# A change to a kernel

A Trainium2 kernel in raw Bass. Each change is traced through the code before it is run; then its result is given, and at the end why.

## The inputs

From the reference program:

~~~python
D_MODEL = 1024
BATCH = 1
SEQ = 512
DEPTH = 1
CTX_LEN = 256
GRID_W = 64
CHUNK = 64
N_DIR = 2
GLA_HEADS = 4
GLA_DK = 64
GLA_DV = 128
GLA_RANK = 16
GLA_TAU = 16.0
GLA_QK = GLA_HEADS * GLA_DK
GLA_V = GLA_HEADS * GLA_DV
GDN_HEADS = 4
GDN_DK = 128
GDN_DV = 128
GDN_QK = GDN_HEADS * GDN_DK
GDN_V = GDN_HEADS * GDN_DV
CONV_K = 3
CONV_CH = 2 * GDN_QK + GDN_V
EPS = 1e-6
SPLIT_SIZES = (GLA_QK, GLA_QK, GLA_V, GLA_V, N_DIR * GLA_RANK,
               GDN_QK, GDN_QK, GDN_V, GDN_V, N_DIR * GDN_HEADS, N_DIR * GDN_HEADS,
               2 * D_MODEL)
D_IN = sum(SPLIT_SIZES)
DEPTH_2 = 2
HEAD_DIM = 64
NSA_HEADS = 4
NSA_KV_HEADS = 1
CMP_LEN = 32
CMP_STRIDE = 16
CMP_HIDDEN = 128
SEL_BLOCK = 64
SEL_TOP = 16
NSA_WINDOW = 512
MLA_HEADS = 4
MLA_Q_RANK = 256
MLA_KV_RANK = 128
MLA_NOPE = 64
MLA_ROPE = 32
MLA_V = 64
ROPE_THETA = 10000.0
SWA_HEADS = 8
SWA_KV_HEADS = 1
SWA_WINDOW = 128
REL_BUCKETS = 32
REL_MAX_DIST = 512
N_BIAS_HEADS = NSA_HEADS + SWA_HEADS
NEG = -1e30
def setup_inputs(seed=0):
    out = dict(first_inputs(seed))
    for name, value in second_inputs(seed + 1).items():
        if name != "x":
            out[name + "_2"] = value
    return out
def setup_inputs(seed=0):
    import zlib
    import numpy as np
    out = dict(_drawn_inputs(seed))
    spreads = {}
    factors = {'c_ctx': 2.693,
     'gla_ub': 5.999,
     'gla_onorm': 4.464,
     'gdn_onorm': 4.427,
     'b_gate': 4.251,
     'mla_q_norm_2': 3.016,
     'swa_sinks_2': 6.147}
    for name, (base, spread) in spreads.items():
        noise = np.random.default_rng([zlib.crc32(name.encode()), seed]).standard_normal(out[name].shape)
        drawn = base * np.exp(spread * noise) if base else spread * noise
        out[name] = __import__('jax').numpy.asarray(drawn.astype(out[name].dtype))
    for name, factor in factors.items():
        out[name] = (out[name] * factor).astype(out[name].dtype)
    return out
~~~

## The kernel

This version passes the check below. Parts that the changes do not touch are left out, as marked.

~~~python
import itertools
import numpy as np
import concourse.bass as bass
from concourse import mybir
F32 = mybir.dt.float32
ACT = mybir.ActivationFunctionType
ALU = mybir.AluOpType
AX = mybir.AxisListType
EPS = 1e-6
# ... lines 10 to 17 stand in the diff
    def __call__(self, *name):
        self.n += 1
# ... lines 20 to 25 left out
    def mark(self, *name):
        self.at[name] = self.n
# ... lines 28 to 32 left out
        self.go, self.sem, self.count, self.seen = eng, sem, count, {}
    def wait_ge(self, sem, value):
        if value > self.seen.get(sem, 0):
            self.seen[sem] = value
            self.go.wait_ge(sem, value)
# ... lines 38 to 44 left out
        self.banks, self.k, self.ring, self.of, self.before, self.emptied = banks, 0, list(range(8)), {}, {}, {}
    def begin(self):
        self.k, self.ring, self.now = 0, list(range(8)), {}
    def take(self, t, *name, bank=None):
        b = bank
        if b is None:
            b = self.ring[self.k % len(self.ring)]
            self.k += 1
        if b in self.now:
            for sem, value in self.emptied.get(self.now[b], ()):
                t.wait_ge(sem, value)
        self.now[b] = name
        self.of[name] = b
        return self.banks[b]
    def __getitem__(self, name):
        return self.banks[self.of.get(name, 0)]
    def empty(self, sem, count, *name):
        self.emptied[name] = self.emptied.get(name, ()) + ((sem, count.n),)
def program(nc, I, out):
    nc_allow = nc.allow_non_contiguous_dma(reason="small strided loads")
    nc_allow.__enter__()
    sv, sa, sg, st = (nc.alloc_semaphore(f"{e}_finished") for e in ("vector", "scalar", "gpsimd", "tensor"))
    nv, na, ng, nt = Count(), Count(), Count(), Count()
# ... lines 68 to 78 left out
    TOT = 53184
    AR = nc.alloc_sbuf_tensor("AR", [128, TOT], F32)
# ... lines 81 to 86 left out
    ps = Banks([nc.alloc_psum_tensor(f"P{i}", [128, 512], F32) for i in range(8)])
    def mm(t, o, l, r, s, p):
        return t.matmul(o, l, r, start=s, stop=p, skip_group_check=True)
# ... lines 90 to 92 left out
    wl = []
# ... lines 94 to 99 left out
        for src, t, n in wl[k]:
# ... lines 101 to 105 left out
        return sum(len(src) if isinstance(src, list) else 1 for src, t, n in wl[k])
    def weights(t, k):
        t.wait_ge(s_ring[ring_slot(k)], 16 * sum(wparts(i) for i in range(k + 1) if ring_slot(i) == ring_slot(k)))
        return wviews(k)
# ... lines 110 to 112 left out
        for d, (src, t, n) in zip(wviews(k), wl[k]):
# ... lines 114 to 132 left out
    W2 = len(wl)
    for l in range(2):
        w2 = I["w_in_2"][l].rearrange("(t p) n -> p t n", p=128)
        wo2 = I["w_out_2"][l].rearrange("(t p) n -> p t n", p=128)
        def cols(*parts):
            return ([w2[:, :, c:c + n] for c, n in parts], 8, sum(n for _, n in parts))
        wl.append([cols((N_Q, 256), (384, 64), (512, 64), (256, 128))])
        wl.append([cols((448, 64), (576, 64), (N_G, 12), (S_KV + 64, 64)), cols((S_KV, 64))])
# ... lines 141 to 151 stand in the diff
    ident = cst[:, C_ID:C_ID + 128]
    sel = cst[:, C_SEL:C_SEL + 2]
    tri = [cst[:, C_TRI + 128 * n:C_TRI + 128 * n + 128] for n in range(2)]
    ones = cst[:, C_ONES:C_ONES + 128]
    blk = cst[:, C_BLK:C_BLK + 128]
    level = [[cst[:, C_LVL + 64 * (6 * n + i):C_LVL + 64 * (6 * n + i) + 64] for i in range(6)] for n in range(2)]
    nstrict, incl = ([cst[:, c + 64 * n:c + 64 * n + 64] for n in range(2)] for c in (C_NST, C_INC))
    eye = cst[:, C_EYE:C_EYE + 64]
    ropc = cst[:, C_ROPE:C_ROPE + 64]
    rops = cst[:, C_ROPE + 64:C_ROPE + 128]
# ... lines 162 to 167 stand in the diff
    gt_bc = sb(1024)
    keep0 = top[0]
    stage, stage2 = sb(128), sb(128)
    ROWS = [("bmod", I["b_mod"][0].rearrange("(a p) -> a p", p=128), 24),
            ("norm_g", I["norm_g"][0].rearrange("(a p) -> a p", p=128), 8),
            ("ub", I["gla_ub"][0].rearrange("n (a p) -> (n a) p", p=128), 4),
# ... lines 174 to 180 left out
    for name, _, k in ROWS:
        R[name] = nrows
        nrows += k
    def vc(name, k=0, w=1):
        return vec[:, R[name] + k:R[name] + k + w]
# ... lines 186 to 207 left out
    def setup_s(s):
        s.go.dma_start(cinv[:, :, 0], I["c"][0].rearrange("(p t) -> p t", t=8)).then_inc(s_c, 16)
        s.go.dma_start(cinv[:, :, 1], I["c_ctx"].rearrange("(p t) -> p t", t=8)).then_inc(s_c, 16)
        s.go.dma_start(cst[:, 0:C_TRI], I["consts"][:, 0:C_TRI]).then_inc(s_cst, 16)
        for i in range(4):
            s.go.dma_start(xsv[:, 2 + i, :], I["x"][0, 128 * i:128 * i + 128, :]).then_inc(s_x[2 + i], 16)
        for i in range(2):
            s.go.dma_start(xsv[:, i, :], I["ctx"][0, 128 * i:128 * i + 128, :]).then_inc(s_x[i], 16)
# ... lines 216 to 218 left out
        s.go.dma_start(cst[:, C_TRI:], I["consts"][:, C_TRI:]).then_inc(s_cst2, 16)
# ... lines 220 to 225 left out
    def setup_t(t):
# ... lines 227 to 230 left out
        t.go.transpose(p[:, 128:236], stage2[0:108, 0:128], ident[0:108, 0:108]).then_inc(st, nt("vec"))
        t.wait_ge(s_rl, 16)
        p = ps.take(t, "rl")
        t.go.transpose(p[0:32, 0:12], rl[0:12, 0:32], ident[0:12, 0:12]).then_inc(st, nt("rl"))
# ... lines 235 to 252 left out
        for a in range(4):
            t.wait_ge(sv, nv["xn", 2 + a])
# ... lines 255 to 261 left out
        t.wait_ge(sv, nv["xn", 1])
# ... lines 263 to 272 left out
    def rsq_v(v, o, x, scale, *name):
        v.do.tensor_scalar(o, x, scale, EPS, ALU.mult, ALU.add).then_inc(sv, nv("rsq", *name))
        v.wait_ge(sg, ng[("rsq",) + name])
    def rsq_g(g, o, *name):
        g.wait_ge(sv, nv[("rsq",) + name])
        g.do.tensor_tensor(o, o, mhalf_c[0:o.shape[0], :].to_broadcast([o.shape[0], o.shape[1]]), ALU.pow).then_inc(sg, ng("rsq", *name))
    def setup_v(v):
# ... lines 280 to 292 left out
        v.do.tensor_scalar(vc("bgate", 0, 16), vc("bgate", 0, 16), 0.5, None, ALU.mult).then_inc(sv, nv())
        v.do.scalar_tensor_tensor(out=bg, in0=vc("bmod", 8, 8), scalar=1.0, in1=vc("norm_g", 0, 8), op0=ALU.add, op1=ALU.mult).then_inc(sv, nv())
# ... lines 295 to 298 left out
        def turned(k):
# ... lines 300 to 307 left out
            if k < 2:
                v.do.tensor_tensor(B_, pmv, bm, ALU.add).then_inc(sv, nv("modAB", k))
            else:
                v.do.tensor_tensor(A_, pmv, g_, ALU.mult).then_inc(sv, nv())
                v.do.tensor_tensor(A_, A_, bg_, ALU.add).then_inc(sv, nv("modAB", k))
# ... lines 313 to 315 left out
        for i in range(2, 6):
            v.do.tensor_scalar(xsv[:, i, :], xsv[:, i, :], rstd[:, i:i + 1], None, ALU.mult).then_inc(sv, nv("xn", i))
        v.wait_ge(sa, na["squares", 1])
        rsq_v(v, rstd[:, 0:2], ss[:, 0:2], 1.0 / 1024, "ctx")
        for i in range(2):
            v.do.tensor_scalar(xsv[:, i, :], xsv[:, i, :], rstd[:, i:i + 1], None, ALU.mult).then_inc(sv, nv("xn", i))
# ... lines 322 to 329 left out
        for k in range(4):
            turned(k)
            for m in range(4 * (k - 2), 4 * (k - 1), 2):
                if k >= 2:
                    v.do.tensor_scalar(hT[:, m, :], hT[:, m, :], modA[:, m:m + 1], modB[:, m:m + 1], ALU.mult, ALU.add).then_inc(sv, nv("hT", m))
        for m in range(0, 8, 2):
            v.do.tensor_scalar(hC[:, m, :], hC[:, m, :], modA[:, 8 + m:9 + m], modB[:, 8 + m:9 + m], ALU.mult, ALU.add).then_inc(sv, nv("hC", m))
        nv.mark("at", "setup")
    def setup_a(a):
        for name, ap, k in ROWS:
            a.go.dma_start(stage[R[name]:R[name] + k, 0:128], ap).then_inc(s_rows, 16)
        a.go.dma_start(stage2[0:108, 0:128], I["gdn_conv"][0].rearrange("a b (m p) -> (a b m) p", p=128)).then_inc(s_rows, 16)
        a.go.dma_start(rl[0:12, :], I["rel_bias_2"]).then_inc(s_rl, 16)
        a.go.dma_start(oh[0:33, 0:640], I["onehot"][:, 0:640]).then_inc(s_oh, 16)
        a.go.dma_start(oh[0:33, 640:1280], I["onehot"][:, 1024:1664]).then_inc(s_oh, 16)
# ... lines 345 to 430 left out
    def gla_s(s):
        s.wait_ge(sg, ng["up0"])
        for n in range(2):
            s.go.dma_start(up[16 * n:16 * n + 16, 256 * n:256 * n + 256], I["gla_up"][0, n]).then_inc(s_up, 16)
        meet(s, "setup")
        s.go.dma_start(tabs[:, 0:8], I["gdn_a_log"][0:1].rearrange("a n h -> a (n h)").to_broadcast([128, 8])).then_inc(s_tabs, 16)
        s.go.dma_start(tabs[:, 8:16], I["gdn_dt_bias"][0:1].rearrange("a n h -> a (n h)").to_broadcast([128, 8])).then_inc(s_tabs, 16)
# ... lines 438 to 469 left out
        ps.ring = [0, 1, 2, 3]
# ... lines 471 to 484 left out
        ps.ring = list(range(8))
# ... lines 486 to 563 left out
        for hp in range(2):
# ... lines 565 to 589 left out
        v.do.scalar_tensor_tensor(out=U[:, qs, :], in0=U[:, qs, :], scalar=0.0, in1=E[:, qs, :], op0=ALU.min, op1=ALU.subtract).then_inc(sv, nv())
# ... lines 591 to 689 left out
        a_.do.activation(u2, u, ACT.Abs, bias=0.0, scale=1.0).then_inc(sa, na())
        a_.do.activation(u2, u2, ACT.Exp, bias=0.0, scale=-1.0).then_inc(sa, na())
# ... lines 692 to 694 left out
        a_.do.activation(E, U, ACT.Abs, bias=0.0, scale=1.0).then_inc(sa, na())
        a_.do.activation(E, E, ACT.Exp, bias=0.0, scale=-1.0).then_inc(sa, na())
        a_.do.activation(u2, u2, ACT.Ln, bias=one_c, scale=1.0).then_inc(sa, na("a_log"))
        a_.do.activation(E, E, ACT.Ln, bias=one_c, scale=1.0).then_inc(sa, na("softplus"))
        for hp in range(2):
# ... lines 700 to 924 left out
        for k, (xv, sc) in enumerate(segs):
# ... lines 926 to 949 left out
    S = [D(512).rearrange("p (h d) -> p h d", h=4) for n in range(2)]
# ... lines 951 to 1173 left out
    def delta_v(v):
# ... lines 1175 to 1182 left out
        v.do.scalar_tensor_tensor(out=nbe, in0=eg, scalar=-1.0, in1=be, op0=ALU.mult, op1=ALU.mult).then_inc(sv, nv())
        ps.empty(sv, nv, "gam")
        for a in TILES:
            v.wait_ge(st, nt["kk", a])
            kv = ps["kk", a].rearrange("p (b s j) -> p b s j", b=4, s=2)
# ... lines 1188 to 1299 left out
    def delta_a(a_):
        meet(a_, "conv")
        a_.wait_ge(sv, nv["gam"])
        a_.do.activation(eg, gam, ACT.Exp, bias=0.0, scale=1.0).then_inc(sa, na("eg"))
        a_.wait_ge(sv, nv["ed"])
        a_.do.activation(ed, ed, ACT.Exp, bias=0.0, scale=1.0).then_inc(sa, na("ed"))
        a_.wait_ge(st, nt["gam"])
        a_.wait_ge(sv, nv["be"])
        for c in range(2):
            src = ps["gam",][:, 256 + 48 * c:304 + 48 * c].rearrange("p (a n h) -> p a n h", a=6, n=2)
            for n in range(2):
                a_.do.activation(decd[:, n, :, :, c], src[:, :, n, :], ACT.Exp, bias=0.0, scale=1.0).then_inc(sa, na("dec"))
# ... lines 1312 to 1346 left out
        def late(what, m):
            if what == "mga":
# ... lines 1349 to 1351 left out
                a_.do.activation(sgm[:, m % 2, :], ps["mga", m][:, :], ACT.Tanh, bias=vc("bgate", m), scale=0.5).then_inc(sa, na("mga", m))
# ... lines 1353 to 1355 left out
    def delta_g(g):
# ... lines 1357 to 1364 left out
        def lower(n, k_):
# ... lines 1366 to 1370 left out
            g.do.tensor_tensor(b4(m), b4(m), mask4(eye), ALU.add).then_inc(sg, ng("a", n, k_))
# ... lines 1372 to 1496 left out
    def gate_b(a, m):
        a.wait_ge(st, nt["mgb", m])
        a.do.activation(sgb[:, m, :], ps["mgb", m][:, :], ACT.Tanh, bias=vc("bgate", 8 + m), scale=0.5).then_inc(sa, na("mgb", m))
# ... lines 1500 to 1505 left out
    def merge_v(v):
        meet(v, "yb")
        for m in range(8):
            v.wait_ge(sa, na["mgb", m])
            v.wait_ge(st, nt["pb", m])
            v.do.scalar_tensor_tensor(out=gpart[:, m % 2, :], in0=sgb[:, m, :], scalar=1.0, in1=ps["pb", m][:, :],
                                      op0=ALU.add, op1=ALU.mult).then_inc(sv, nv("pb", m))
            ps.empty(sv, nv, "pb", m)
            v.do.tensor_tensor(merged[:, m, :], merged[:, m, :], gpart[:, m % 2, :], ALU.add).then_inc(sv, nv())
# ... lines 1515 to 1518 left out
    XR = AR[:, gap_hi:gap_hi + 4096].rearrange("p (a n) -> p a n", a=4)
# ... lines 1520 to 1522 left out
    xn = AR[:, keep0 + 4096:keep0 + 8192].rearrange("p (a n) -> p a n", a=4)
    nsm = cst[:, C_LVL:C_LVL + 4]
# ... lines 1525 to 1528 left out
    hT2 = Tw(4096).rearrange("p (t n) -> p t n", t=8)
# ... lines 1530 to 1534 left out
        return bass.AP(tensor=brow_d.tensor, offset=640 * h + first, ap=[[1, 128], [1, n]])
# ... lines 1536 to 1539 left out
    def wo_s(s):
        meet(s, "merge")
        for a in range(4):
            s.go.dma_start(XR[:, a, :], I["x"][0, 128 * a:128 * a + 128, :]).then_inc(s_xr, 16)
        s.go.dma_start(fg, I["final_g"].rearrange("(a n) -> a n", a=1).to_broadcast([128, 1024])).then_inc(s_fg, 16)
        for k in range(13):
            h, first, n, _ = bias_of(k)
# ... lines 1547 to 1566 left out
    def wo_v(v):
# ... lines 1568 to 1570 left out
        for a in range(4):
            for j in range(2):
                v.wait_ge(st, nt["wo", a, j])
                if a:
                    v.wait_ge(sa, na["xn", a - 1])
# ... lines 1576 to 1578 left out
                v.do.tensor_tensor(xv, xv, tmp[:, 0:512], ALU.add).then_inc(sv, nv("x1", a))
            v.wait_ge(sa, na["x1", a])
            rsq_v(v, s4[:, a:a + 1], s4[:, a:a + 1], 1.0 / 1024, "x1", a)
            v.do.scalar_tensor_tensor(out=XR[:, a, :], in0=XR[:, a, :], scalar=s4[:, a:a + 1], in1=fg, op0=ALU.mult, op1=ALU.mult).then_inc(sv, nv("x2", a))
            norm_row_v(v, a, 0)
        for k in range(13):
            n, dst = bias_of(k)[2:]
            v.wait_ge(st, nt["bias", k])
            src = ps["bias", k][:, 0:n]
            v.do.tensor_copy(dst, src if k < 5 else src.rearrange("p (b j) -> p b j", b=2)).then_inc(sv, nv("bias"))
            ps.empty(sv, nv, "bias", k)
    def wo_a(a_):
        meet(a_, "merge")
        for a in range(4):
            a_.wait_ge(sv, nv["x1", a])
            a_.do.activation(tmp, XR[:, a, :], ACT.Square, bias=0.0, scale=1.0, accum_out=s4[:, a:a + 1]).then_inc(sa, na())
# ... lines 1595 to 1598 left out
    def wo_g(g):
        meet(g, "merge")
        for a in range(4):
            rsq_g(g, s4[:, a:a + 1], "x1", a)
            rsq_g(g, nsm[:, a:a + 1], "row", 0, a)
    def norm_row_a(a_, a, junk_):
        a_.do.activation(junk_, XR[:, a, :], ACT.Square, bias=0.0, scale=1.0, accum_out=nsm[:, a:a + 1]).then_inc(sa, na())
    def norm_row_v(v, a, l):
        v.wait_ge(sa, na["xn", a] if l == 0 else na["xn2", a])
        rsq_v(v, nsm[:, a:a + 1], nsm[:, a:a + 1], 1.0 / 1024, "row", l, a)
        v.do.tensor_scalar(xn[:, a, :], XR[:, a, :], nsm[:, a:a + 1], None, ALU.mult).then_inc(sv, nv("xrow", l))
    L = Space(*two_mark, gap_hi)
    sm = L(64)
    pe_st, peT, sinks = L(128), L(32), L(8)
    pst = L(1024)
    qT = L(1024).rearrange("p (a n) -> p a n", a=2)
    KS, KW, SK = L(512), L(512), L(516)
    SKb = SK.rearrange("p (b j) -> p b j", b=4)
    SQ = L(2048).rearrange("p (a n) -> p a n", a=4)
    VN_ = L(816).rearrange("p (a n) -> p a n", a=4)
    KVm = L(2048).rearrange("p (a n) -> p a n", a=4)
    QM = L(2048).rearrange("p (h n) -> p h n", h=4)
    KM = L(2048).rearrange("p (h n) -> p h n", h=4)
    KC, VC = L(64), L(256).rearrange("p (h d) -> p h d", h=4)
    gt_ = L(48).rearrange("p (a k) -> p a k", a=4)
    Pc, PcT = L(128).rearrange("p (h c) -> p h c", h=4), L(128)
    lm = (L.a, L.b)
# ... lines 1626 to 1633 stand in the diff
    QBh = QB.rearrange("p a (h k) -> p a h k", h=4)
    At = Space(*lm, gap_hi)
    NJP, NJT, NJD, NJS = 4, 2, 3, 8
    PT_at = At.b
    PT = [[At(512) for _ in range(2)] for _ in range(NJT)]
    assert At.b == PT_at + 1024 * NJT
    PB = [[At(512) for _ in range(2)] for _ in range(NJP)]
    DG = [[At(128) for _ in range(2)] for _ in range(NJD)]
# ... lines 1642 to 1649 stand in the diff
        w0 = W2 + 11 * l
        meet(s, f"layer{l}")
        s.go.dma_start(pe_st[0:32, :], I["cmp_pos_2"][l].rearrange("k (t s) d -> (k t) (s d)", s=2)).then_inc(s_pe, 16)
        s.go.dma_start(sinks, I["swa_sinks_2"][l:l + 1, :].to_broadcast([128, 8])).then_inc(s_sk, 16)
        s.go.dma_start(pst, I["norm_post_2"][l:l + 1, :].to_broadcast([128, 1024])).then_inc(s_pst, 16)
        for k in range(w0 + (2 if l == 0 else 3), w0 + 11):
# ... lines 1656 to 1659 left out
        else:
            for a in range(4):
                s.wait_ge(sv, nv["y", l, a])
                s.go.dma_start(out[0, 128 * a:128 * a + 128, :], XR[:, a, :]).then_inc(s_out, 16)
            s.wait_ge(s_out, 64)
    def pT(t, p, w, c, m, name):
        for t8 in range(8):
            x = mm(t.go, p[0:m, :], w[:, t8, c:c + m], hT2[:, t8, :], t8 == 0, t8 == 7)
        x.then_inc(st, nt(*name))
# ... lines 1669 to 1672 left out
    def two_t(t, l):
        w0 = W2 + 11 * l
        nt.mark("at", f"layer{l}")
        meet(t, f"layer{l}")
        for m in range(8):
            p = ps.take(t, "h2", l, m)
            for a in range(4):
                x = t.go.transpose(p[:, 128 * a:128 * a + 128], xn[:, a, 128 * m:128 * m + 128], ident)
            x.then_inc(st, nt("h2", l, m))
        t.wait_ge(s_pe, 16 * (l + 1))
        p = ps.take(t, "pe", l)
        t.go.transpose(p[:, 0:32], pe_st[0:32, :], ident[0:32, 0:32]).then_inc(st, nt("pe", l))
        t.wait_ge(sv, nv["h2", l])
        t.wait_ge(sa, na["h2", l])
        w, = weights(t, w0)
# ... lines 1688 to 1706 left out
        nt.mark("weights", w0 + 2)
        w, = weights(t, w0 + 3)
        for a in range(4):
            p = ps.take(t, "sq", l, a)
# ... lines 1711 to 1729 stand in the diff
            p = ps.take(t, "ct", l, k)
# ... lines 1731 to 1737 stand in the diff
            for k in range(2):
                x = mm(t.go, p[:, 0:384], cqT[:, k, 128 * a:128 * a + 128], wq[:, k, :], k == 0, k == 1)
# ... lines 1740 to 1746 stand in the diff
            p = ps.take(t, "qm", l, h)
            for a in range(4):
                x = t.go.transpose(p[0:96, 128 * a:128 * a + 128], QBh[:, a, h, :], ident)
            x.then_inc(st, nt("qm", l, h))
            p = ps.take(t, "km", l, h)
            for a in range(4):
                x = t.go.transpose(p[0:64, 128 * a:128 * a + 128], KVm[:, a, 128 * h:128 * h + 64], ident)
            x.then_inc(st, nt("km", l, h))
        t.wait_ge(sv, nv["rk", l])
        p = ps.take(t, "kr", l)
# ... lines 1757 to 1769 stand in the diff
        for m in range(1, 8, 2):
            v.wait_ge(st, nt["h2", l, m])
# ... lines 1772 to 1778 stand in the diff
            for r1 in (0, 64):
                v.do.tensor_copy(dst[r1:r1 + 64, :], ps["ksw", l][r0:r0 + 64, :]).then_inc(sv, nv())
# ... lines 1781 to 1787 left out
        for r1 in (0, 64):
            v.do.tensor_copy(SKb[r1:r1 + 64, :, 1:129], ps["sk", l][0:64, :].rearrange("p (b j) -> p b j", b=4)).then_inc(sv, nv())
        ps.empty(sv, nv, "sk", l)
        v.wait_ge(s_sk, 16 * (l + 1))
        v.do.tensor_scalar(bias_c[:, :, 128:129], sinks.unsqueeze(2), -1.0, None, ALU.mult).then_inc(sv, nv())
# ... lines 1793 to 1797 left out
        v.do.tensor_scalar(gt_, gt_, 0.5, 0.5, ALU.mult, ALU.add).then_inc(sv, nv())
        v.do.tensor_scalar(gt_[:, 0, 0:12:3], gt_[:, 0, 0:12:3], rowok, None, ALU.mult).then_inc(sv, nv())
        v.do.tensor_scalar(sm[:, 8:12], sm[:, 8:12], 0.5, None, ALU.mult).then_inc(sv, nv())
        rsq_v(v, sm[:, 8:16], sm[:, 8:16], 1.0 / 128, "mla", l)
        for a in range(4):
# ... lines 1803 to 1821 stand in the diff
                    v.do.tensor_scalar(KC[r1:r1 + 64, r1 // 2:r1 // 2 + 31], ps["c", l, 0][0:64, 0:31], 0.5, None, ALU.mult).then_inc(sv, nv())
            else:
# ... lines 1824 to 1848 stand in the diff
            return x.rearrange("p (a k) -> p a k", a=4).unsqueeze(2).to_broadcast([128, 4, nh, 16])
        r = [rp[:, k, 0:64 * nh].rearrange("p (a h k) -> p a h k", a=4, h=nh) for k in range(4)]
# ... lines 1851 to 1855 left out
        v.do.tensor_tensor(x2, r[2], r[3], ALU.add).then_inc(sv, nv())
    def two_a(a_, l):
        na.mark("at", f"layer{l}")
        meet(a_, f"layer{l}")
        for m in range(0, 8, 2):
            a_.wait_ge(st, nt["h2", l, m])
            a_.do.activation(hT2[:, m, :], ps["h2", l, m][:, :], ACT.Copy, bias=0.0, scale=vc("pre", 8 * l + m)).then_inc(sa, na("h2", l))
# ... lines 1863 to 1867 left out
        a_.wait_ge(st, nt["kvc", l])
        for kv in range(2):
            r0 = 64 * kv
            a_.do.activation(KC2[kv][0:64, :], ps["kvc", l][r0:r0 + 64, :], ACT.Copy, bias=0.0, scale=1.0).then_inc(sa, na())
            a_.do.activation(KC2[kv][64:128, 0:511], ps["kvc", l][r0:r0 + 64, 1:512], ACT.Copy, bias=0.0, scale=1.0).then_inc(sa, na("kvc", l))
        ps.empty(sa, na, "kvc", l)
        a_.wait_ge(sv, nv["vn2", l])
        a_.do.activation(gt_, VN_[:, :, 128:140], ACT.Tanh, bias=0.0, scale=0.5).then_inc(sa, na("gates", l))
# ... lines 1876 to 1881 left out
        for a in range(4):
            a_.wait_ge(st, nt["sq", l, a])
            a_.do.activation(SQ[:, a, :], ps["sq", l, a][:, :], ACT.Copy, bias=0.0, scale=-0.125).then_inc(sa, na())
# ... lines 1885 to 1893 stand in the diff
            ps.empty(sa, na, "qb", l, a)
# ... lines 1895 to 1900 stand in the diff
            ps.empty(sa, na, "qm", l, h)
# ... lines 1902 to 1916 stand in the diff
    JOBS = []
    for qb in range(4):
        JOBS += [(qb, *x) for x in (("slc", 0), ("win", 0), ("swa", 0), ("slc", 1), ("win", 1), ("swa", 1),
                                    ("mla", 0), ("swa", 2), ("mla", 1), ("swa", 3))]
# ... lines 1921 to 1926 stand in the diff
            return (0, 1, 129, [1]) if qb == 0 else (qb - 1, 2, 257, [0, 129])
# ... lines 1928 to 1941 left out
    def ends(j):
# ... lines 1943 to 1956 stand in the diff
                    c = 129 * k0 + at[0] if qb == 0 else 129 * k0 + 1
                    c = c - 1 if qb == 0 else c
                    a_, b_ = SQ[r, a, q], SK[r, c:c + nk]
                else:
# ... lines 1961 to 1967 stand in the diff
        def turn(j):
            qb, kind, a = JOBS[j]
# ... lines 1970 to 1982 stand in the diff
            k0, nb, nk, at = keys_of(qb, kind)
            k, c = place(kind, a)
            if kind == ("slc", "swa")[k] and a == 0:
                ps.take(t, "o", l, qb, k, bank=6 + k)
            o = ps["o", l, qb, k]
            for e in range(2):
                t.wait_ge(sv, nv["pT", l, j, e]) if by_vector(j, e) else t.wait_ge(sa, na["pT", l, j, e])
            for b in range(nb):
                for e in range(2):
# ... lines 1992 to 1996 left out
                    x = mm(t.go, o[64 * e:64 * e + 64, c], vv, PT[j % NJT][e][:, 128 * b:128 * b + 128],
                           b == 0 and kind != "win", b == nb - 1)
            x.then_inc(st, nt("pv", l, j))
        def product_cmp(qb, a):
            t.wait_ge(sv, nv["pcT", l, qb])
# ... lines 2002 to 2009 stand in the diff
            if qb < 4 and at == 0:
# ... lines 2011 to 2017 left out
        w0 = W2 + 11 * l
# ... lines 2019 to 2030 left out
    def out_of_psum(e_, sem, count, write, l, j, e):
        qb, kind, a = JOBS[j]
        w_ = 128 * keys_of(qb, kind)[1]
        e_.wait_ge(st, nt["pT", l, j, e])
        if j >= NJT:
            e_.wait_ge(st, nt["pv", l, j - NJT])
        write(PT[j % NJT][e][:, 0:w_], ps["pT", l, j, e][:, 0:w_]).then_inc(sem, count("pT", l, j, e))
        ps.empty(sem, count, "pT", l, j, e)
    def attn_v(v, l):
        meet(v, f"qkv{l}")
        def least(j):
            qb, kind, a = JOBS[j]
            k0, nb, nk, at = keys_of(qb, kind)
            for e in range(2):
                v.wait_ge(st, nt["s", l, j, e])
                if j >= NJP:
                    v.wait_ge(st, nt["pT", l, j - NJP, e])
                v.do.tensor_tensor_reduce(PB[j % NJP][e][:, 0:nk], ps["s", l, j, e][:, 0:nk], bias_for(qb, kind, 2 * a + e, nk), 1.0, 3e38,
                                          ALU.add, ALU.min, mn[:, j % NJS, e:e + 1]).then_inc(sv, nv("min", l, j, e))
# ... lines 2050 to 2053 left out
        def least_cmp(qb):
            nc = 8 * qb + 7
            v.wait_ge(st, nt["scc", l, qb])
            if qb:
                v.wait_ge(st, nt["pcT", l, qb - 1])
            pv = ps["scc", l, qb][:, 0:128].rearrange("p (h c) -> p h c", h=4)[:, :, 0:nc]
            v.do.tensor_tensor(Pc[:, :, 0:nc], pv, bias_cmp(qb, nc), ALU.add).then_inc(sv, nv())
            ps.empty(sv, nv, "scc", l, qb)
            v.do.tensor_reduce(mnc, Pc[:, :, 0:nc], AX.X, ALU.min).then_inc(sv, nv("minc", l, qb))
        def norm_cmp(qb):
            v.wait_ge(sa, na["pc", l, qb])
            v.do.tensor_reduce(suc, Pc[:, :, 0:8 * qb + 7], AX.X, ALU.add).then_inc(sv, nv())
            v.do.reciprocal(suc, suc).then_inc(sv, nv())
            v.do.tensor_tensor(suc, suc, gt_[:, qb, 0:12:3], ALU.mult).then_inc(sv, nv("rc2", l, qb))
        def out_cmp(qb):
            v.wait_ge(st, nt["pcT", l, qb])
            if qb:
                v.wait_ge(st, nt["pvc", l, qb - 1])
            v.do.tensor_copy(PcT, ps["pcT", l, qb][:, 0:128]).then_inc(sv, nv("pcT", l, qb))
            ps.empty(sv, nv, "pcT", l, qb)
        def gated(qb, k):
            v.wait_ge(st, nt["pv", l, PER * qb + 8 + k])
            if k == 0:
                v.wait_ge(st, nt["pvc", l, qb])
            q = slice(128 * qb, 128 * qb + 128)
# ... lines 2079 to 2085 stand in the diff
                        out_of_psum(v, sv, nv, v.do.tensor_copy, l, i - TURN, e)
            qb, at = divmod(i, PER)
# ... lines 2088 to 2100 left out
        for a in range(4):
# ... lines 2102 to 2105 left out
            v.do.tensor_tensor(sm[:, 16 + a:17 + a], sm[:, 2 * a:2 * a + 1], sm[:, 2 * a + 1:2 * a + 2], ALU.add).then_inc(sv, nv())
            rsq_v(v, sm[:, 16 + a:17 + a], sm[:, 16 + a:17 + a], 1.0 / 4096, "y", l, a)
            v.do.tensor_scalar(sm[:, 16 + a:17 + a], sm[:, 16 + a:17 + a], 0.5, None, ALU.mult).then_inc(sv, nv())
            for j in range(2):
# ... lines 2110 to 2112 left out
                v.do.tensor_tensor(xv, xv, OB[j], ALU.add).then_inc(sv, nv("y", l, a))
            if l == 0:
                norm_row_v(v, a, 1)
    def attn_a(a_, l):
# ... lines 2117 to 2125 left out
                a_.do.activation(P, P, ACT.Exp, bias=mn[:, j % NJS, e:e + 1], scale=-1.0, accum_out=su[:, j % NJS, e:e + 1]).then_inc(sa, na("p", l, j, e))
        def expo_cmp(qb):
# ... lines 2128 to 2133 stand in the diff
                    if not by_vector(i - TURN, e):
# ... lines 2135 to 2140 stand in the diff
        for a in range(4):
            for j in range(2):
# ... lines 2143 to 2149 left out
    def attn_g(g, l):
        def diagonal(j):
            qb, kind, a = JOBS[j]
            g.wait_ge(sv, nv["r", l, j])
            if j >= NJD:
                g.wait_ge(st, nt["pT", l, j - NJD, 1])
# ... lines 2156 to 2163 left out
        for i in range(NJ):
            qb, at = divmod(i, PER)
            nc = 8 * qb + 7
            if at == 0:
                g.wait_ge(sv, nv["minc", l, qb])
                g.do.tensor_tensor(Pc[:, :, 0:nc], Pc[:, :, 0:nc], mnc.unsqueeze(2).to_broadcast([128, 4, nc]), ALU.subtract).then_inc(sg, ng("subc", l, qb))
            if at == CMP_SUM + 1:
                g.wait_ge(sv, nv["rc2", l, qb])
                g.do.tensor_tensor(Pc[:, :, 0:nc], Pc[:, :, 0:nc], suc.unsqueeze(2).to_broadcast([128, 4, nc]), ALU.mult).then_inc(sg, ng("pc", l, qb))
# ... lines 2173 to 2207 left out
    with nc.Block() as block:
        @block.tensor
        def _(eng):
            run(tensor, eng, st, nt)
        @block.vector
        def _(eng):
            run(vector, eng, sv, nv)
        @block.scalar
        def _(eng):
            run(scalar, eng, sa, na)
        @block.gpsimd
        def _(eng):
            run(gpsimd, eng, sg, ng)
        @block.sync
        def _(eng):
# ... lines 2223 to 2228 left out
def constants():
# ... lines 2230 to 2246 left out
    pos = np.arange(512, dtype=np.float32)
    inv = (np.float32(10000.0) ** (-np.arange(16, dtype=np.float32) / np.float32(16))).astype(np.float32)
    ang = (pos[:, None] * inv[None, :]).reshape(4, 128, 16).transpose(1, 0, 2).reshape(128, 64)
    c[:, C_ROPE:C_ROPE + 64] = np.cos(ang)
    c[:, C_ROPE + 64:C_ROPE + 128] = np.sin(ang)
# ... lines 2252 to 2257 stand in the diff
    for k, far in ((0, 512), (1, 128)):
        ok = (dist >= 0) & (dist < far)
        b = np.where(ok, t5_bucket(dist), 32)
# ... lines 2261 to 2280 left out
~~~

## The check

Each version is built for the chip and then run in the instruction-level simulator with its race detector on. The run must end, and the outputs must be finite and agree with the reference within bounds. A version can fail by a data race, a semaphore race, a deadlock, NaN or inf, wrong values, a read of memory that it has not written, or a refusal by the build. The simulator fills memory that was never written with NaN and refuses most reads of bytes that still belong to an earlier tile.

## Change 1, to the kernel above

~~~diff
--- before.py
+++ after.py
@@ -10,8 +10,8 @@
 NEG = -1e30
 AQ, AK, AV, AG, ALR, BQ, BK, BV, BG, BB, MG = 0, 256, 512, 1024, 1536, 1568, 2080, 2592, 3104, 3616, 3632
 N_Q, N_KV, N_G, M_CQ, M_CKV, M_KR, S_Q, S_KV, ZC = 0, 256, 640, 652, 908, 1036, 1068, 1580, 1708
-C_ID, C_SEL, C_TRI, C_ONES, C_BLK, C_LVL, C_NST, C_INC, C_EYE, C_ROPE, C_OK, C_REV, C_HEAD = 0, 128, 130, 386, 514, 642, 1410, 1538, 1666, 1730, 1858, 1859, 1987
-C_N = 1991
+C_ID, C_SEL, C_TRI, C_ONES, C_BLK, C_LVL, C_NST, C_INC, C_EYE, C_ROPE, C_OK, C_REV, C_HEAD, C_FOLD = 0, 128, 130, 386, 514, 642, 1410, 1538, 1666, 1730, 1858, 1859, 1987, 1991
+C_N = 2023
 class Count:
     def __init__(self):
         self.n, self.at, self.final = 0, {}, False
@@ -141,11 +141,11 @@
         wl.append([cols((M_CQ, 416))])
         wl.append([cols((S_Q, 512))])
         for kv in range(2):
-            wl.append([(I["cmp_w1_2"][l, kv].rearrange("(t p) n -> p t n", p=128), 16, 128),
-                       (I["cmp_w2_2"][l, kv].rearrange("p (a n) -> p a n", a=1), 1, 64)])
+            wl.append([(I["cmp_w1_2"][l, kv].rearrange("(t p) n -> p t n", p=128), 16, 128)])
         wl.append([(I["mla_w_uq_2"][l].rearrange("(t p) n -> p t n", p=128), 2, 384),
-                   (I["mla_w_ukv_2"][l].rearrange("(t p) n -> p t n", p=128), 1, 512)])
-        wl += [[cols((ZC + 512 * j, 512))] for j in range(2)]
+                   (I["mla_w_ukv_2"][l].rearrange("(t p) n -> p t n", p=128), 1, 512),
+                   (I["cmp_w2_2"][l].rearrange("k p n -> p k n"), 2, 64)])
+        wl += [[cols((ZC + 512 - 512 * j, 512))] for j in range(2)]
         wl += [[(wo2[:, :, 512 * j:512 * j + 512], 8, 512)] for j in range(2)]
     csv = sb(256).rearrange("p (t j) -> p t j", j=32)
     cst = sb(C_N)
@@ -162,6 +162,7 @@
     rowok = cst[:, C_OK:C_OK + 1]
     rev = cst[:, C_REV:C_REV + 128]
     head = cst[:, C_HEAD:C_HEAD + 4]
+    fold = cst[:, C_FOLD:C_FOLD + 32]
     eps_c, one_c, zero_c, mhalf_c = sb(1), sb(1), sb(1), sb(1)
     vec = sb(76)
     cvec = sb(108)
@@ -1626,8 +1627,9 @@
     KC2 = [L(512), L(512)]
     QB = L(1536).rearrange("p (a n) -> p a n", a=4)
     rp = L(1024).rearrange("p (k n) -> p k n", k=4)
-    HS, HS4 = L(32), L(128).rearrange("p (h c) -> p h c", h=4)
-    RC = L(512)[:, 0:496].rearrange("p (t c) -> p t c", t=16)
+    HS, HS4 = [L(32), L(32)], L(128).rearrange("p (h c) -> p h c", h=4)
+    RC = [L(512).rearrange("p (t c) -> p t c", t=16) for _ in range(2)]
+    HP = [L(128), L(128)]
     MC = xnf[:, 0:1664].rearrange("p (a n) -> p a n", a=4)
     cqT = xnf[:, 1664:2688].rearrange("p (a n) -> p a n", a=2)
     ckT = xnf[:, 2688:3200]
@@ -1642,8 +1644,7 @@
     mn, su = (At(2 * NJS).rearrange("p (j e) -> p j e", e=2) for _ in range(2))
     mnc, suc = At(4), At(4)
     MJ = AR[:, PT_at:PT_at + 1024]
-    MXT = hT2
-    SZ = AR[:, keep0 + 4096:keep0 + 8192].rearrange("p (m n) -> p m n", m=8)
+    SZ = MXT = AR[:, keep0 + 4096:keep0 + 8192].rearrange("p (m n) -> p m n", m=8)
     OB = [gt_bc[:, 0:512], gt_bc[:, 512:1024]]
     s_pe, s_sk, s_pst, s_out = landing("cmp_pos"), landing("sinks"), landing("norm_post"), landing("out")
     def two_s(s, l):
@@ -1711,19 +1712,13 @@
             pT(t, p, w, 128 * a, 128, ("sq", l, a))
         nt.mark("weights", w0 + 3)
         for kv in range(2):
-            w1, wc2 = weights(t, w0 + 4 + kv)
-            t.wait_ge(sv, nv["rc", l, kv])
-            p = ps.take(t, "hs", l, kv)
-            for k in range(16):
-                x = mm(t.go, p[:, 0:31], w1[:, k, :], RC[:, k, :], k == 0, k == 15)
-            x.then_inc(st, nt("hs", l, kv))
-            t.wait_ge(sv, nv["hs", l, kv])
-            p = ps.take(t, "c", l, kv)
-            if kv == 0:
-                x = mm(t.go, p[0:64, 0:31], wc2[:, 0, :], HS[:, 0:31], True, True)
-            else:
-                x = mm(t.go, p[:, 0:64], HS4.rearrange("p h c -> p (h c)"), wc2[:, 0, :], True, True)
-            x.then_inc(st, nt("c", l, kv))
+            w1, = weights(t, w0 + 4 + kv)
+            t.wait_ge(sg, ng["rc", l, kv])
+            p = ps.take(t, "hp", l, kv)
+            for k in range(4):
+                for q in range(4):
+                    x = mm(t.go, p[32 * q:32 * q + 32, 0:128], RC[kv][:, 4 * k + q, :], w1[:, 4 * k + q, :], k == 0, k == 3)
+            x.then_inc(st, nt("hp", l, kv))
             nt.mark("weights", w0 + 4 + kv)
         t.wait_ge(sv, nv["mcn", l])
         for k in range(3):
@@ -1731,7 +1726,11 @@
             for a in range(4):
                 x = t.go.transpose(p[:, 128 * a:128 * a + 128], MC[:, a, 128 * k:128 * k + 128], ident)
             x.then_inc(st, nt("ct", l, k))
-        wq, wkv = weights(t, w0 + 6)
+        for kv in range(2):
+            t.wait_ge(sv, nv["hp", l, kv])
+            p = ps.take(t, "hs", l, kv)
+            mm(t.go, p[:, 0:32], HP[kv], fold, True, True).then_inc(st, nt("hs", l, kv))
+        wq, wkv, wc2 = weights(t, w0 + 6)
         t.wait_ge(sv, nv["ct", l, 2])
         for a in range(4):
             p = ps.take(t, "qb", l, a)
@@ -1740,7 +1739,17 @@
             x.then_inc(st, nt("qb", l, a))
             p = ps.take(t, "kvm", l, a)
             mm(t.go, p[:, :], ckT[:, 128 * a:128 * a + 128], wkv[:, 0, :], True, True).then_inc(st, nt("kvm", l, a))
+        for kv in range(2):
+            t.wait_ge(sv, nv["hs", l, kv])
+            p = ps.take(t, "c", l, kv)
+            if kv == 0:
+                x = mm(t.go, p[0:64, 0:31], wc2[:, kv, :], HS[0][:, 0:31], True, True)
+            else:
+                x = mm(t.go, p[:, 0:64], HS4.rearrange("p h c -> p (h c)"), wc2[:, kv, :], True, True)
+            x.then_inc(st, nt("c", l, kv))
         nt.mark("weights", w0 + 6)
+        for i in range(8):
+            out_gate(t, l, 7, i)
         t.wait_ge(sv, nv["rq", l])
         t.wait_ge(sa, na["kvm", l, 3])
         for h in range(4):
@@ -1757,13 +1766,27 @@
         for a in range(4):
             x = t.go.transpose(p[0:32, 128 * a:128 * a + 128], MC[:, a, 384:416], ident)
         x.then_inc(st, nt("kr", l))
-        for j in range(2):
-            w, = weights(t, w0 + 7 + j)
-            for m in range(4 * j, 4 * j + 4):
-                p = ps.take(t, "sz", l, m)
-                pT(t, p, w, 128 * (m % 4), 128, ("sz", l, m))
-            nt.mark("weights", w0 + 7 + j)
         nt.mark("at", f"qkv{l}")
+        for i in range(8):
+            out_gate(t, l, 6, i)
+    def out_gate(t, l, m, i, bank=None):
+        k = W2 + 11 * l + 8 - m // 4
+        w, = weights(t, k)
+        if i == 0:
+            ps.take(t, "sz", l, m, bank=bank)
+        x = mm(t.go, ps["sz", l, m][:, :], w[:, i, 128 * (m % 4):128 * (m % 4) + 128], hT2[:, i, :], i == 0, i == 7)
+        if i == 7:
+            x.then_inc(st, nt("sz", l, m))
+            if m in (4, 3):
+                nt.mark("weights", k)
+    def out_gate_v(v, l, m):
+        z = SZ[:, m, :]
+        v.wait_ge(sa, na["sz", l, m])
+        v.do.scalar_tensor_tensor(out=z, in0=z, scalar=1.0, in1=ps["sz", l, m][:, :], op0=ALU.add, op1=ALU.mult).then_inc(sv, nv())
+        ps.empty(sv, nv, "sz", l, m)
+    def out_gate_a(a_, l, m):
+        a_.wait_ge(st, nt["sz", l, m])
+        a_.do.activation(SZ[:, m, :], ps["sz", l, m][:, :], ACT.Tanh, bias=0.0, scale=0.5).then_inc(sa, na("sz", l, m))
     def two_v(v, l):
         nv.mark("at", f"layer{l}")
         meet(v, f"layer{l}")
@@ -1772,7 +1795,7 @@
             v.do.tensor_scalar(hT2[:, m, :], ps["h2", l, m][:, :], vc("pre", 8 * l + m), None, ALU.mult).then_inc(sv, nv("h2", l))
             ps.empty(sv, nv, "h2", l, m)
         v.wait_ge(st, nt["pe", l])
-        v.do.tensor_copy(peT, ps["pe", l][:, 0:32]).then_inc(sv, nv())
+        v.do.tensor_copy(peT, ps["pe", l][:, 0:32]).then_inc(sv, nv("peT", l))
         ps.empty(sv, nv, "pe", l)
         v.wait_ge(st, nt["ksw", l])
         for dst, r0 in ((KS, 0), (KW, 64)):
@@ -1803,19 +1826,24 @@
             v.do.tensor_scalar(MC[:, a, 0:256], MC[:, a, 0:256], sm[:, 8 + a:9 + a], None, ALU.mult).then_inc(sv, nv())
             v.do.tensor_scalar(MC[:, a, 256:384], MC[:, a, 256:384], sm[:, 12 + a:13 + a], None, ALU.mult).then_inc(sv, nv("mcn", l))
         for kv in range(2):
-            src = bass.AP(tensor=KC2[kv].tensor, offset=KC2[kv].offset, ap=[list(KC2[kv].ap[0]), [2, 16], [16, 31]])
-            v.wait_ge(sa, na["kvc", l])
-            if kv:
-                v.wait_ge(st, nt["hs", l, 0])
-            v.do.tensor_tensor(RC, src, peT[:, 16 * kv:16 * kv + 16].unsqueeze(2).to_broadcast([128, 16, 31]), ALU.add).then_inc(sv, nv("rc", l, kv))
+            v.wait_ge(st, nt["hp", l, kv])
+            v.do.tensor_copy(HP[kv], ps["hp", l, kv][:, 0:128]).then_inc(sv, nv("hp", l, kv))
+            ps.empty(sv, nv, "hp", l, kv)
+        for k in range(3):
+            g = vc("qn", 2 * l + k) if k < 2 else vc("kvn", l)
+            v.wait_ge(st, nt["ct", l, k])
+            v.do.tensor_scalar(cqT[:, k, :] if k < 2 else ckT, ps["ct", l, k][:, :], g, None, ALU.mult).then_inc(sv, nv("ct", l, k))
+            ps.empty(sv, nv, "ct", l, k)
+        for kv in range(2):
             v.wait_ge(sa, na["hs", l, kv])
             hs = ps["hs", l, kv][:, 0:31]
             if kv == 0:
-                v.do.scalar_tensor_tensor(out=HS[:, 0:31], in0=HS[:, 0:31], scalar=1.0, in1=hs, op0=ALU.add, op1=ALU.mult).then_inc(sv, nv("hs", l, kv))
+                v.do.scalar_tensor_tensor(out=HS[0][:, 0:31], in0=HS[0][:, 0:31], scalar=1.0, in1=hs, op0=ALU.add, op1=ALU.mult).then_inc(sv, nv("hs", l, kv))
             else:
-                v.do.scalar_tensor_tensor(out=HS4[:, :, 0:31], in0=HS[:, 0:31].unsqueeze(1).to_broadcast([128, 4, 31]), scalar=1.0,
+                v.do.scalar_tensor_tensor(out=HS4[:, :, 0:31], in0=HS[1][:, 0:31].unsqueeze(1).to_broadcast([128, 4, 31]), scalar=1.0,
                                           in1=hs.unsqueeze(1).to_broadcast([128, 4, 31]), op0=ALU.add, op1=ALU.mult).then_inc(sv, nv("hs", l, kv))
             ps.empty(sv, nv, "hs", l, kv)
+        for kv in range(2):
             v.wait_ge(st, nt["c", l, kv])
             if kv == 0:
                 for r1 in (0, 64):
@@ -1824,25 +1852,16 @@
                 v.do.scalar_tensor_tensor(out=VC, in0=ps["c", l, 1][:, 0:64].unsqueeze(1).to_broadcast([128, 4, 64]), scalar=0.5,
                                           in1=head.unsqueeze(2).to_broadcast([128, 4, 64]), op0=ALU.mult, op1=ALU.mult).then_inc(sv, nv())
             ps.empty(sv, nv, "c", l, kv)
-        for k in range(3):
-            g = vc("qn", 2 * l + k) if k < 2 else vc("kvn", l)
-            v.wait_ge(st, nt["ct", l, k])
-            v.do.tensor_scalar(cqT[:, k, :] if k < 2 else ckT, ps["ct", l, k][:, :], g, None, ALU.mult).then_inc(sv, nv("ct", l, k))
-            ps.empty(sv, nv, "ct", l, k)
         v.wait_ge(sa, na["kvm", l, 3])
         rope_v(v, QBh[:, :, :, 64:80], QBh[:, :, :, 80:96], 4)
         nv.mark("rq", l)
         rope_v(v, MC[:, :, 384:400].unsqueeze(2), MC[:, :, 400:416].unsqueeze(2), 1)
         nv.mark("rk", l)
+        out_gate_v(v, l, 7)
         v.wait_ge(st, nt["kr", l])
         for h in range(4):
             v.do.tensor_copy(KM[64:96, h, :], ps["kr", l][0:32, :]).then_inc(sv, nv())
         ps.empty(sv, nv, "kr", l)
-        for m in range(8):
-            z = SZ[:, m, :]
-            v.wait_ge(sa, na["sz", l, m])
-            v.do.scalar_tensor_tensor(out=z, in0=z, scalar=1.0, in1=ps["sz", l, m][:, :], op0=ALU.add, op1=ALU.mult).then_inc(sv, nv())
-            ps.empty(sv, nv, "sz", l, m)
         nv.mark("at", f"qkv{l}")
     def rope_v(v, x1, x2, nh):
         def tab(x):
@@ -1885,9 +1904,7 @@
             ps.empty(sa, na, "sq", l, a)
         for kv in range(2):
             a_.wait_ge(st, nt["hs", l, kv])
-            if kv:
-                a_.wait_ge(st, nt["c", l, 0])
-            a_.do.activation(HS[:, 0:31], ps["hs", l, kv][:, 0:31], ACT.Tanh, bias=0.0, scale=0.5).then_inc(sa, na("hs", l, kv))
+            a_.do.activation(HS[kv][:, 0:31], ps["hs", l, kv][:, 0:31], ACT.Tanh, bias=0.0, scale=0.5).then_inc(sa, na("hs", l, kv))
         for a in range(4):
             a_.wait_ge(st, nt["qb", l, a])
             a_.do.activation(QB[:, a, :], ps["qb", l, a][:, 0:384], ACT.Copy, bias=0.0, scale=-(96 ** -0.5)).then_inc(sa, na())
@@ -1895,6 +1912,7 @@
             a_.wait_ge(st, nt["kvm", l, a])
             a_.do.activation(KVm[:, a, :], ps["kvm", l, a][:, :], ACT.Copy, bias=0.0, scale=1.0).then_inc(sa, na("kvm", l, a))
             ps.empty(sa, na, "kvm", l, a)
+        out_gate_a(a_, l, 7)
         for h in range(4):
             a_.wait_ge(st, nt["qm", l, h])
             a_.do.activation(QM[0:96, h, :], ps["qm", l, h][0:96, :], ACT.Copy, bias=0.0, scale=1.0).then_inc(sa, na())
@@ -1902,15 +1920,18 @@
             a_.wait_ge(st, nt["km", l, h])
             a_.do.activation(KM[0:64, h, :], ps["km", l, h][0:64, :], ACT.Copy, bias=0.0, scale=1.0).then_inc(sa, na())
             ps.empty(sa, na, "km", l, h)
-        for m in range(8):
-            a_.wait_ge(st, nt["sz", l, m])
-            a_.do.activation(SZ[:, m, :], ps["sz", l, m][:, :], ACT.Tanh, bias=0.0, scale=0.5).then_inc(sa, na("sz", l, m))
         na.mark("at", f"qkv{l}")
     def two_g(g, l):
         ng.mark("at", f"layer{l}")
         meet(g, f"layer{l}")
-        for z in (SKb[:, :, 0:1], KC, HS4, Pc):
+        for z in (SKb[:, :, 0:1], KC, HS4, Pc, RC[0][:, :, 31:32], RC[1][:, :, 31:32]):
             g.do.memset(z, 0.0).then_inc(sg, ng("q0", l))
+        g.wait_ge(sv, nv["peT", l])
+        g.wait_ge(sa, na["kvc", l])
+        for kv in range(2):
+            src = bass.AP(tensor=KC2[kv].tensor, offset=KC2[kv].offset, ap=[list(KC2[kv].ap[0]), [2, 16], [16, 31]])
+            g.do.tensor_tensor(RC[kv][:, :, 0:31], src, peT[:, 16 * kv:16 * kv + 16].unsqueeze(2).to_broadcast([128, 16, 31]),
+                               ALU.add).then_inc(sg, ng("rc", l, kv))
         rsq_g(g, sm[:, 8:16], "mla", l)
         ng.mark("at", f"qkv{l}")
         meet(g, f"qkv{l}")
@@ -1921,6 +1942,12 @@
     NJ, PER = len(JOBS), 10
     TURN, PV = 3, 4
     CMP_EXP, CMP_SUM, CMP_TURN, CMP_PV = 1, 2, 5, (6, 8)
+    GATES = [(m, i) for m in (5, 4, 0, 1, 2, 3) for i in range(8)]
+    PER_JOB = 4
+    FILLED = len(GATES) // PER_JOB
+    def gates_in(i):
+        x = GATES[PER_JOB * i:PER_JOB * i + PER_JOB]
+        return x, [m for m, k in x if k == 7]
     GROUP = ({"slc": 0, "win": 0, "mla": 2}, {"swa": 0})
     def keys_of(qb, kind):
         if kind == "swa":
@@ -1943,14 +1970,15 @@
         return {8: 0, 9: 1}.get(j % PER)
     def attn_t(t, l):
         meet(t, f"qkv{l}")
-        sc, pt = itertools.cycle((0, 1, 2)), itertools.cycle((3, 4, 5))
+        few = itertools.cycle((0, 1)), itertools.cycle((3, 4))
+        all_ = itertools.cycle((2, 0, 1)), itertools.cycle((5, 3, 4))
         def score(j):
             qb, kind, a = JOBS[j]
             q = slice(128 * qb, 128 * qb + 128)
             k0, nb, nk, at = keys_of(qb, kind)
             for e in range(2):
                 r = slice(64 * e, 64 * e + 64)
-                p = ps.take(t, "s", l, j, e, bank=next(sc))
+                p = ps.take(t, "s", l, j, e, bank=next(rings[0]))
                 if kind == "mla":
                     a_, b_ = QM[0:96, 2 * a + e, q], KM[0:96, 2 * a + e, 0:nk]
                 elif kind == "swa":
@@ -1961,7 +1989,7 @@
                     a_, b_ = qT[r, a, q], (KS if kind == "slc" else KW)[r, 0:nk]
                 mm(t.go, p[:, 0:nk], a_, b_, True, True).then_inc(st, nt("s", l, j, e))
         def score_cmp(qb):
-            p = ps.take(t, "scc", l, qb, bank=next(sc))
+            p = ps.take(t, "scc", l, qb, bank=next(rings[0]))
             for a in range(2):
                 x = mm(t.go, p[:, 64 * a:64 * a + 64], qT[:, a, 128 * qb:128 * qb + 128], KC, True, True)
             x.then_inc(st, nt("scc", l, qb))
@@ -1970,13 +1998,13 @@
             k0, nb, nk, at = keys_of(qb, kind)
             for e in range(2):
                 t.wait_ge(sg, ng["dg", l, j, e])
-                p = ps.take(t, "pT", l, j, e, bank=next(pt))
+                p = ps.take(t, "pT", l, j, e, bank=next(rings[1]))
                 for b in range(nb):
                     x = mm(t.go, p[:, 128 * b:128 * b + 128], PB[j % NJP][e][:, at[b]:at[b] + 128], DG[j % NJD][e], True, True)
                 x.then_inc(st, nt("pT", l, j, e))
         def turn_cmp(qb):
             t.wait_ge(sg, ng["pc", l, qb])
-            p = ps.take(t, "pcT", l, qb, bank=next(pt))
+            p = ps.take(t, "pcT", l, qb, bank=next(rings[1]))
             t.go.transpose(p[:, 0:128], Pc.rearrange("p h c -> p (h c)"), ident).then_inc(st, nt("pcT", l, qb))
         def product(j):
             qb, kind, a = JOBS[j]
@@ -2002,8 +2030,11 @@
             o = ps["o", l, qb, 0]
             mm(t.go, o[:, 128 * a:128 * a + 128], VC[:, 2 * a:2 * a + 2, :].rearrange("p h d -> p (h d)"), PcT, False, True).then_inc(st, nt("pvc", l, qb))
         for i in range(NJ + PV):
+            rings = few if i <= FILLED else all_
             if TURN <= i < NJ + TURN:
                 turn(i - TURN)
+            for m, k in gates_in(i)[0]:
+                out_gate(t, l, m, k, bank=(2, 5)[m % 2])
             if i < NJ:
                 score(i)
             qb, at = divmod(i, PER)
@@ -2079,7 +2110,10 @@
             v.do.tensor_tensor(MXT[:, 4 * k:4 * k + 4, q], ps["o", l, qb, k][:, :].rearrange("p (a n) -> p a n", a=4),
                                SZ[:, 4 * k:4 * k + 4, q], ALU.mult).then_inc(sv, nv("mixed", l, qb, k))
             ps.empty(sv, nv, "o", l, qb, k)
+        out_gate_v(v, l, 6)
         for i in range(NJ + PV):
+            for m in gates_in(i - 1)[1] if i else ():
+                out_gate_v(v, l, m)
             if i >= TURN and i < NJ + TURN:
                 for e in range(2):
                     if by_vector(i - TURN, e):
@@ -2128,6 +2162,7 @@
             P = Pc[:, :, 0:8 * qb + 7]
             a_.wait_ge(sg, ng["subc", l, qb])
             a_.do.activation(P, P, ACT.Exp, bias=0.0, scale=-1.0).then_inc(sa, na("pc", l, qb))
+        out_gate_a(a_, l, 6)
         for i in range(NJ + PV):
             if i >= TURN and i < NJ + TURN:
                 for e in range(2):
@@ -2135,6 +2170,8 @@
                         out_of_psum(a_, sa, na, lambda o, x: a_.do.activation(o, x, ACT.Copy, bias=0.0, scale=1.0), l, i - TURN, e)
             if i < NJ:
                 expo(i)
+            for m in gates_in(i)[1]:
+                out_gate_a(a_, l, m)
             qb, at = divmod(i, PER)
             if qb < 4 and at == CMP_EXP:
                 expo_cmp(qb)
@@ -2252,6 +2289,7 @@
     c[:, C_OK] = i >= 31
     c[:, C_REV:C_REV + 128] = -np.eye(128)[::-1]
     c[:, C_HEAD:C_HEAD + 4] = i[:, None] // 32 == np.arange(4)
+    c[:, C_FOLD:C_FOLD + 32] = i[:, None] % 32 == np.arange(32)
     j = np.arange(1024)
     oh = np.zeros((33, 2048), np.float32)
     dist = 511 - j
~~~

### Trace

1. The hunks in order.
- Constants: `C_FOLD` = 1991, `C_N` = 2023, 32 more columns in `cst`.
- `wl`: entries w0+4 and w0+5 lose `cmp_w2`. Entry w0+6 gains it as a third part `[128, 2, 64]`. The two ZC halves swap order.
- Views: `fold`; `HS` and `RC` become pairs; `HP` is new; `MXT` moves from `hT2` onto `SZ`.
- `two_t`: compression becomes `hp` then `hs` then `c`. Gate chunk 7 runs before the `rq` wait, and chunk 6 after the `qkv` mark.
- New `out_gate`, `out_gate_v`, `out_gate_a`.
- `two_v`, `two_a`, `two_g`: reordered, and `rc` moves to GpSimd.
- Attention: `GATES`, bank rings `few`/`all_`, gate work in the three loops.
- `constants`: the fold matrix.

2. Weight indices. For m = 7, 6, 5, 4 `k = W2 + 11 * l + 8 - m // 4` gives w0+7, which now holds `ZC + 512`, columns of m 4 to 7. For m = 0..3 it gives w0+8, `ZC`. Order of use is 7, 6, 5, 4, 0, 1, 2, 3. The mark `if m in (4, 3)` therefore falls on the last user of each entry. Entry w0+6 is marked after `c`, its last user. Still eleven entries per layer. This closes.

3. Compression arithmetic. `hp` writes `p[32 * q:32 * q + 32, 0:128]` with `RC[kv][:, 4 * k + q, :]` (128x32) and `w1[:, 4 * k + q, :]` (128x128). Four groups are open in one bank, each with start at k=0. Do the starts clear each other? The Trainium skill (PSUM) gives the cleared region as bank x written quadrants, and each q is its own quadrant. So they are independent; column tiles 0/32/64/96 are legal on the TensorE page. `HP` row 32q+c holds partial q of column c. The `fold` product sums rows with equal `i % 32`, giving `[128, 32]` with hidden units on partitions. This equals the old 16-term sum.

4. Column 31 of `RC`: is it written? `two_g` memsets `RC[0][:, :, 31:32]` and `RC[1]`, then writes 0:31. The count `ng("rc", ...)` includes the earlier increments. The `src` pattern reaches 2*15 + 16*30 = 510, inside `KC2[...][64:128, 0:511]`. `KC2` is awaited through `sa kvc` and `peT` through the new name `nv("peT", l)`. GpSimd touches SBUF only. `fold` lies in the same `C_TRI:` load as `head` and `rev`. The printed tensor waits do not show that load's wait, but `st` work in the earlier phases uses those constants and `meet` stands between. This closes.

5. Cycle between GpSimd and VectorE? GpSimd does `rc` before `rsq_g(..., "mla")`. `rc` needs `peT` (VectorE, early) and `kvc` (ScalarE, before `hs`). VectorE reaches `rsq_v mla` after `peT`. TensorE does `hp` before waiting for `mcn`. There is no cycle.

6. PSUM ring in `two_t`, eight deep. Numbering takes from `sq`: sq 0-3, hp 4-5, ct 6-8, hs 9-10, qb/kvm 11-18, c 19-20, sz7 21, qm/km 22-29, kr 30, sz6 31. Take 17 needs hs0 emptied: VectorE, after ScalarE's tanh, both ahead of anything later. Take 27 needs c0: VectorE before its `kvm` wait. Take 29 (km3) needs sz7: `out_gate_v(v, l, 7)` stands before VectorE's `kr` wait, and `out_gate_a(a_, l, 7)` before `qm`. Take 31 needs km0 from ScalarE. No deadlock.

7. Overlay of `SZ`. `xn` is the same bytes as `SZ`, `keep0 + 4096:keep0 + 8192`. The definition of `xnf` is left out; if it is this region flat, `MC`, `cqT`, `ckT` fill 0:3200. `SZ[7]` is 3584:4096, clear of them, written by ScalarE after `sz` 7, so after the `h2` transposes. `SZ[6]` is 3072:3584 and overlaps `ckT`. It is written in `attn_a`, after `qkv`; `ckT`'s readers precede `nt.mark("at", f"qkv{l}")`, as does the last `MC` read, `kr`. Chunks 0 to 5 come later still.

8. Gate loop. Four products per trip: m=5 at i 0-1 (bank 5), m=4 at 2-3 (bank 2), m=0 at 4-5 (bank 2), m=1 at 6-7 (5), m=2 at 8-9 (2), m=3 at 10-11 (5). At i=4 TensorE retakes bank 2 and waits for chunk 4 emptied by VectorE. VectorE does that at the start of its trip 4, after ScalarE's trip 3, both dependent on TensorE trip 3 only. `FILLED` = 12, so i=0..12 use banks 0,1 and 3,4. From 13 `all_` starts with 2 and 5, whose occupants were emptied at VectorE trips 10 and 12, and `take` waits for them. Two-bank score ring: at i=1 the takes need job 0's e=1 bank and `scc`, both freed by VectorE on trip 0 if `least_cmp(0)` runs there (call line left out). `sz` 6 is emptied before the loop. Closed.

9. First use of the gates. `gated(0, 0)` waits for pv 8, issued at TensorE trip 12. VectorE runs `out_gate_v(v, l, 3)` at the start of trip 12, ahead of it in program order. The in-place product over `SZ[:, 4 * k:4 * k + 4, q]` touches each column once. `hT2` stays intact for the gate products, since `MXT` no longer lives there.

10. End of layer 0. `norm_row_v(v, a, 1)` writes `xn[:, a, :]`, which is now also `MXT` chunks 2a and 2a+1. TensorE reads all chunks of `MXT` for the output product of every a. Can the write for a=0 overtake the reads for a=1..3? The write follows `v.wait_ge(sa, ... na["xn2", a])`. ScalarE's tail is left out beyond `for a in range(4): for j in range(2):`. If all squares of the products precede the first `xn2`, the count of `xn2` 0 includes a wait for the last product and the write is ordered. If the row norm sits inside the a loop, this is a race. Seven lines are left out; one loop for the squares followed by another for the row norms fits them, but the printed lines do not settle it.

11. Space. The overlay after `lm` is KC2 1024, QB 1536, rp 1024, HS 64, HS4 128, RC 1024, HP 256 = 5056 floats. The attention overlay from the same `lm` has at least PT 2048 + PB 4096 + DG 768 = 6912. The attention side stays larger, so only the 32 columns of `cst` grow, 128 bytes; the total cannot be formed.

12. Removed waits. ScalarE's `c 0` wait protected the shared `HS`, now split. VectorE's `hs 0` wait protected the shared `RC`, also split. `HS4` and `KC` are zeroed by GpSimd before its `mla` increment, which VectorE awaits before writing them.

13. Weighing. Arithmetic, banks, ring order and weight marks all hold. The riskiest new access is the layer-0 `xn` write over `MXT`, guarded by the `xn2` wait in `norm_row_v`, whose strength rests on left-out lines. No certain fault appears; the forecast is a pass, with a data race as the alternative.

Verdict before the run: it passes the check (chance of passing: 66 in 100).

### Result

The version failed with a data race.

~~~text
RaceCondition: Single-core race (core 0)
WRITE(AR) without proper synchronization with prior op READ(AR) which is PE instruction #4082, but this WRITE is only synchronized with PE instructions through #4073.
Prior Instruction I-4930 :  PE Matmult out=[dt.float32@P2_set:[[512, 128], [1, 512]]] in=[dt.float32@AR_set+8192:[[53184, 128], [1, 512]], dt.float32@AR_set+20003:[[53184, 128], [1, 128]]] start_tensor_calc=True stop_tensor_calc=False tile_size=(128, 128) tile_position=(0, 0) 
Current Instruction I-8570 : DVE TensorScalarPtr wait:S[vector_finished]>=907 out=[dt.float32@AR_set+19875:[[53184, 128], [1, 1024]]] in=[dt.float32@AR_set+26019:[[53184, 128], [1, 1024]], dt.float32@AR_set+13186:[[53184, 128], [1, 1]]] op0=AluOpType.mult reverse0=False op1=AluOpType.bypass reverse1=False apply_transpose=False is_tensor_scalar_addr=False is_scalar_tensor_tensor=False is_tensor_tensor_scan=False negate_second_output=False  update:S[vector_finished]++1
~~~

## Trying a fix

Step 10 found it: VectorE's write at 19875 is `xn[:, 0, :]`; PE #4082 still reads `MXT[:, 0, 128:256]` at 20003, beyond the wait's #4073. The setter is `SZ = MXT = ...`. A repair can separate them; `hT2` needs no extra wait, as all gate products precede the `pv` `gated` awaits.

~~~diff
--- before.py
+++ after.py
@@ -1645,5 +1645,6 @@
     mnc, suc = At(4), At(4)
     MJ = AR[:, PT_at:PT_at + 1024]
-    SZ = MXT = AR[:, keep0 + 4096:keep0 + 8192].rearrange("p (m n) -> p m n", m=8)
+    MXT = hT2
+    SZ = AR[:, keep0 + 4096:keep0 + 8192].rearrange("p (m n) -> p m n", m=8)
     OB = [gt_bc[:, 0:512], gt_bc[:, 512:1024]]
     s_pe, s_sk, s_pst, s_out = landing("cmp_pos"), landing("sinks"), landing("norm_post"), landing("out")
~~~

The row norm then lands only on `SZ`, whose last readers are earlier VectorE products. The mixed values land on `hT2`; the first is written after pv 8 of trip 12, while the last gate product is in trip 11 of TensorE. No wait, count or allocation changes. The remaining risk is a fault in layer 1 or in the values that the race hid. Chance of passing: 88 in 100.

The patched version passed the check.

The run confirms that `MXT = hT2` removes the reported race; the patched version was not run on a chip. It cures the fault by separating the two buffers, adding no wait. It gives up only the placing of `MXT` on `SZ`. Reading 19875 as the start of `xn` is an inference, since the value of `keep0` is not printed. A wait for TensorE's `nt["at", "layer1"]` before the layer-0 row norms is another likely place, untried.

## Why change 1 failed

A write into bytes whose old values another engine still has to read must be ordered after the last of those reads; here one row's wait does not cover the products of the later rows. Before the change `hT2` kept the products' operand apart, and `SZ`, though it shared with `xn`, was last read by VectorE itself. The Trainium skill (architecture page) calls unsynced concurrent access a real hazard: TensorE could take normalised rows as weights.

The trace in hindsight. Step 10 named the right buffers and asked the right question: "Can the write for a=0 overtake the reads for a=1..3?" It then leaned on a guess, that ScalarE runs one loop for the squares and another for the row norms, which it said "fits" the left-out lines, though it granted that the printed lines do not settle it. Step 13 weighed that open point towards a pass, writing that no certain fault appears.

The printed code pointed the other way. The call under `if l == 0:` sits inside the same `for a in range(4)` that adds row a into `XR`, and its printed wait is the per-row `na["xn2", a]`. No printed wait asks for the last product. The left-out ScalarE lines could have supplied that order, so certainty was not available, but the likelier forecast was a race.

The ring takes in step 6, the gate trips in step 8 and the sums 5056 and 6912 in step 11 hold. The gate trips of step 8 also show why `hT2` was free for the mixed values: its gate products end before the first of them is written.

To carry over. When a buffer that later iterations still read is laid over one written row by row in a pipelined loop, find for each row the order that puts its write after the last read of the old values in those bytes. Here every product reads a slice of each chunk of `MXT`, so the write of row 0 needs the products of the last row. If no printed wait or program order gives it, treat the overlay as a likely race.
